# A change to a kernel

A Trainium2 kernel in Tile. Each change is traced through the code before it is run; then its result is given, and at the end why.

## The inputs

From the reference program:

~~~python
D_MODEL = 1024
BATCH = 1
SEQ = 2048
DEPTH = 1
N_META = 16
BLOCK = 128
WINDOW = 128
HEAD_DIM = 64
ATT_Q_HEADS = D_MODEL // HEAD_DIM
ATT_KV_HEADS = max(ATT_Q_HEADS // 8, 1)
ATT_GROUP = ATT_Q_HEADS // ATT_KV_HEADS
ATT_WIDTH = ATT_Q_HEADS * HEAD_DIM
ATT_KV_WIDTH = ATT_KV_HEADS * HEAD_DIM
ROPE_THETA = 10000.0
RWKV_HEAD = 64
RWKV_HEADS = D_MODEL // RWKV_HEAD
RWKV_WIDTH = RWKV_HEADS * RWKV_HEAD
DECAY_LORA = 64
ICLR_LORA = 64
RWKV_SHIFT_WIDTH = 3 * RWKV_WIDTH + DECAY_LORA + ICLR_LORA
RMS_EPS = 1e-6
GN_EPS = 64e-5
NEG_INF = -1e30
SPLIT_SIZES = (ATT_WIDTH, ATT_KV_WIDTH, ATT_KV_WIDTH, ATT_WIDTH, RWKV_WIDTH, RWKV_WIDTH, RWKV_WIDTH, DECAY_LORA, ICLR_LORA, RWKV_WIDTH, D_MODEL, D_MODEL)
IN_WIDTH = 2 * ATT_WIDTH + 2 * ATT_KV_WIDTH + 4 * RWKV_WIDTH + DECAY_LORA + ICLR_LORA + 2 * D_MODEL
kernel_name = 'hybrid_swa_sink_rwkv7_gated_merge'
_drawn_inputs = setup_inputs
def setup_inputs(seed: int = 0) -> dict:
    key = jax.random.key(seed)
    ks = jax.random.split(key, 20)
    f32 = jnp.float32
    def nrm(k, shape, s):
        return jax.random.normal(k, shape, f32) * s
    L = DEPTH
    return {
        'x': nrm(ks[0], (BATCH, SEQ, D_MODEL), 1.0),
        'meta_tokens': nrm(ks[1], (N_META, D_MODEL), 1.0),
        'norm_w': 1.0 + nrm(ks[2], (L, D_MODEL), 0.05),
        'w_in': nrm(ks[3], (L, D_MODEL, IN_WIDTH), D_MODEL ** -0.5),
        'att_sinks': nrm(ks[4], (L, ATT_Q_HEADS), 1.0),
        'rk_mu': jax.random.uniform(ks[5], (L, RWKV_SHIFT_WIDTH), f32, 0.0, 1.0),
        'rk_w0': jax.random.uniform(ks[6], (L, RWKV_WIDTH), f32, -6.0, -1.0),
        'rk_w2': nrm(ks[7], (L, DECAY_LORA, RWKV_WIDTH), 0.1),
        'rk_a0': nrm(ks[8], (L, RWKV_WIDTH), 0.5),
        'rk_a2': nrm(ks[9], (L, ICLR_LORA, RWKV_WIDTH), 0.5 * ICLR_LORA ** -0.5),
        'rk_k_k': 0.85 + nrm(ks[10], (L, RWKV_WIDTH), 0.05),
        'rk_k_a': 1.0 + nrm(ks[11], (L, RWKV_WIDTH), 0.05),
        'rk_r_k': nrm(ks[12], (L, RWKV_HEADS, RWKV_HEAD), 0.1),
        'rk_ln_w': 1.0 + nrm(ks[13], (L, RWKV_WIDTH), 0.05),
        'rk_ln_b': nrm(ks[14], (L, RWKV_WIDTH), 0.01),
        'w_branch_att': nrm(ks[15], (L, ATT_WIDTH, D_MODEL), ATT_WIDTH ** -0.5),
        'w_branch_rwkv': nrm(ks[16], (L, RWKV_WIDTH, D_MODEL), RWKV_WIDTH ** -0.5),
        'w_out': nrm(ks[17], (L, D_MODEL, D_MODEL), D_MODEL ** -0.5),
        'final_norm_w': 1.0 + nrm(ks[18], (D_MODEL,), 0.05),
    }
def setup_inputs(seed=0):
    import zlib
    import numpy as np
    out = dict(_drawn_inputs(seed))
    spreads = {}
    factors = {'att_sinks': 37.835,
     'rk_w2': 4.74,
     'rk_k_k': 10.205,
     'rk_k_a': 3.175,
     'rk_ln_w': 3.577,
     'rk_ln_b': 27.452}
    for name, (base, spread) in spreads.items():
        noise = np.random.default_rng([zlib.crc32(name.encode()), seed]).standard_normal(out[name].shape)
        drawn = base * np.exp(spread * noise) if base else spread * noise
        out[name] = __import__('jax').numpy.asarray(drawn.astype(out[name].dtype))
    for name, factor in factors.items():
        out[name] = (out[name] * factor).astype(out[name].dtype)
    return out
~~~

## The kernel

This version passes the check below. Parts that the changes do not touch are left out, as marked.

~~~python
import math
from contextlib import ExitStack
import numpy as np
import concourse.bass as bass
import concourse.tile as tile
from concourse import mybir
from concourse._compat import with_exitstack
F32 = mybir.dt.float32
F32R = mybir.dt.float32r
F16 = mybir.dt.float16
BF16 = mybir.dt.bfloat16
I32 = mybir.dt.int32
# ... lines 13 to 15 left out
PSUM = bass.MemoryType.PSUM
DRAM = bass.MemoryType.DRAM
P = 128
D = 1024
KT = D // P
SEQ = 2048
META = 16
T = SEQ + META
NH = 16
C = 64
CAP = 5 * C
GC = 9
# ... lines 28 to 39 left out
class K:
# ... lines 41 to 51 left out
    def constants(self, ctx):
        nc, tc, i = self.nc, self.tc, self.i
        c = ctx.enter_context(tc.tile_pool(name="const", bufs=1))
        self.cpool = c
        def ones(shape, name):
            t = c.tile(shape, F32, name=name, tag=name)
# ... lines 58 to 72 left out
        self.scan1 = c.tile([P, CAP], BF16, name="scan1", tag="scan1")
        nc.gpsimd.memset(self.scan1, 1.0)
        nc.gpsimd.memset(self.scan1.rearrange("p (c t) -> p c t", t=C)[:, :, 0:1], 0.0)
        with tc.tile_pool(name="par", bufs=1) as pool, tc.tile_pool(name="par_ps", bufs=1, space=PSUM) as pp:
            rows = pool.tile([P, P], F32, name="rows")
            nc.gpsimd.memset(rows, 0.0)
            mu = i["rk_mu"].rearrange("o (n p) -> (o n) p", p=P)
            nc.sync.dma_start(rows[0:25], mu)
            for n in ("w0", "a0", "k_k", "k_a", "ln_w", "ln_b"):
                nc.sync.dma_start(rows[PR[n]:PR[n] + 8], i["rk_" + n].rearrange("o (n p) -> (o n) p", p=P))
            nc.sync.dma_start(rows[PR["r_k"]:PR["r_k"] + 8], i["rk_r_k"].rearrange("o (n h) d -> (o n) (h d)", h=2))
            pt = pp.tile([P, P], F32, name="pt")
            self.tr(pt, rows, self.ident)
            self.par = c.tile([P, NPR], F32, name="par", tag="par")
            nc.vector.tensor_copy(self.par, pt[:, :NPR])
# ... lines 88 to 95 left out
        nc.gpsimd.memset(self.eps, 1e-6)
    def pcol(self, name, p):
        return self.par[:, PR[name] + p:PR[name] + p + 1]
    def fetch(self, key):
# ... lines 100 to 107 stand in the diff
        nc = self.nc
        if key not in self.wraw:
            self.fetch(key)
        raw = self.wraw[key][0]
        sc = self.wpool.tile([P, 8], F32, name="wsc", tag="wsc", bufs=8)
        for h in range(2):
            nc.vector.tensor_reduce(sc[:, h:h + 1], raw[:, 4 * h:4 * h + 4].rearrange("p k c -> p (k c)"), axis=AX.X,
# ... lines 115 to 117 left out
        all_ = self.wpool.tile([P, P], F32, name="wall", tag="wall", bufs=2)
        nc.sync.dma_start(row.rearrange("o p -> p o"), sc[:, 0:1])
        nc.sync.dma_start(all_, row.to_broadcast((P, P)))
        self.wraw[key] = raw, sc, all_
    def ready(self, key):
        nc = self.nc
        if key not in self.wraw or self.wraw[key][1] is None:
            self.measure(key)
        raw, sc, all_ = self.wraw.pop(key)
        e, sw, d, hd = (sc[:, j:j + 1] for j in range(2, 6))
        if key[0] in self.hd:
            hd = self.hd[key[0]][:, key[1]:key[1] + 1]
        nc.vector.tensor_reduce(e, all_, axis=AX.X, op=ALU.max)
        nc.vector.tensor_scalar(e.bitcast(I32), e.bitcast(I32), EXPONENT, None, op0=ALU.bitwise_and)
        nc.vector.tensor_scalar(e, e, 2.0 ** -64, None, op0=ALU.max)
        nc.vector.tensor_scalar(sw.bitcast(I32), e.bitcast(I32), -1.0, float((254 + 13) << 23), op0=ALU.mult,
# ... lines 134 to 143 stand in the diff
            nc.scalar.mul(raw[:, k:k + 4], raw[:, k:k + 4], sw)
        for k in range(0, KT, 4):
            nc.gpsimd.tensor_tensor(lo[:, k:k + 4], raw[:, k:k + 4], hi[:, k:k + 4], op=ALU.subtract)
        self.wready[key] = hi, lo, d, hd
    def w_in(self, name, p):
        key = name, p
        if key not in self.wready:
            self.ready(key)
        return self.wready.pop(key)
    def proj(self, out, w, c0, c1):
        hi, lo = w[:2]
        n = 0
        for k in range(KT):
            for a, b in ((hi, self.uh), (hi, self.ul), (lo, self.uh)):
                self.mm(out, lhsT=a[:, k], rhs=b[:, k, c0:c1], start=(n == 0), stop=(n == 3 * KT - 1))
                n += 1
            if k < KT - 1:
                yield c1 - c0
    def u_scale(self, ctx):
        nc, tc, i = self.nc, self.tc, self.i
        pool = ctx.enter_context(tc.tile_pool(name="u", bufs=1))
        self.uh = pool.tile([P, KT, 2 + T], F16, name="uh", tag="uh")
        self.ul = pool.tile([P, KT, 2 + T], F16, name="ul", tag="ul")
        self.ud = pool.tile([P, 1], F32, name="ud", tag="ud")
        self.hd = {n: self.cpool.tile([P, 8], F32, name="hd", tag="hd" + n) for n in ("ga", "gr")}
    def make_u(self):
        nc, tc, i = self.nc, self.tc, self.i
        p1, p2, ps = self.u1, self.u2, self.ups
        nw = p1.tile([P, D], F32, name="nw")
        nc.sync.dma_start(nw, i["norm_w"].to_broadcast((P, D)))
        sc = p1.tile([P, 4], F32, name="usc")
        e, us = sc[:, 1:2], sc[:, 2:3]
        nc.vector.tensor_reduce(sc[:, 0:1], nw, axis=AX.X, op=ALU.max, apply_absolute_value=True)
# ... lines 177 to 183 left out
        jobs = [(i["meta_tokens"], META, 2)]
        for b in range(SEQ // P):
            jobs.append((i["x"][0, b * P:(b + 1) * P, :], P, 2 + META + b * P))
        for src, n, c0 in jobs:
            x = p2.tile([P, D], F32, name="x", tag="x", bufs=3)
            nc.sync.dma_start(x[:n], src)
            sq = p2.tile([P, D], F32, name="sq", tag="sq")
            ss = p2.tile([P, 1], F32, name="ss", tag="ss")
            nc.scalar.activation(sq[:n], x[:n], AF.Square, accum_out=ss[:n])
# ... lines 193 to 195 left out
            for g in range(2):
                pt = ps.tile([P, 4, P], F32, name="pt", tag="pt")
                for k in range(4):
                    kk = 4 * g + k
                    self.tr(pt[:, k, :n], x[:n, kk * P:(kk + 1) * P], self.ident[:n, :n])
                h = self.uh[:, 4 * g:4 * g + 4, c0:c0 + n]
                nc.scalar.copy(h, pt[:, :, :n])
                nc.vector.tensor_tensor(self.ul[:, 4 * g:4 * g + 4, c0:c0 + n], pt[:, :, :n], h, op=ALU.subtract)
            yield
# ... lines 205 to 212 left out
        nc.scalar.activation(z[:, pad:pad + n], pz[:, 2:2 + n], AF.Identity, scale=mu[:, 1:2])
        nc.vector.scalar_tensor_tensor(z[:, pad:pad + n], pz[:, 1:1 + n], mu[:, 0:1], z[:, pad:pad + n], op0=ALU.mult,
                                       op1=ALU.add)
    def span(self, c, n):
# ... lines 217 to 223 stand in the diff
        todo = [(p, gi) for p in pairs for gi in range(len(groups))]
        self.wraw, self.wready = {}, {}
# ... lines 226 to 233 stand in the diff
                self.ups = c2.enter_context(tc.tile_pool(name="ups", bufs=3, space=PSUM))
                pq = c2.enter_context(tc.tile_pool(name="uq", bufs=3, space=PSUM))
                gen = self.make_u()
                have = 0
                w = mu = None
                jobs = []
                for grp in groups:
                    jobs += [("lo",) + x for x in grp]
                for c, n in [j[1:] for j in jobs]:
                    a, b, pad = self.span(c, n)
                    while have < b:
                        next(gen)
                        have = have + P if have else META
                        if w is None and have > META:
                            w = self.w_in("lo", 0)
                            mu = self.mus(w, 24, self.wpool)
# ... lines 250 to 252 left out
                    pz = pq.tile([P, 512], F32, name="pz", tag="pz")
                    for _ in self.proj(pz[:, :b - a + 2], w, a, b + 2):
                        pass
                    self.mix(lo[:, c * C:(c + n) * C], pz, b - a, pad, mu)
                for _ in gen:
                    pass
                nc.scalar.activation(lo[0:64], lo[0:64], AF.Tanh)
                for nm in ("ka", "va"):
                    w = self.w_in(nm, 0)
                    for s, (a, b) in enumerate([(0, META)] + [(META + 512 * s, META + 512 * s + 512) for s in range(4)]):
                        pz = pq.tile([P, 512], F32, name="pz", tag="pz")
                        for _ in self.proj(pz[:, :b - a], w, 2 + a, 2 + b):
                            pass
# ... lines 266 to 277 stand in the diff
            for _ in self.projections(todo[0][0], groups[todo[0][1]], w3, z):
                pass
            queue = list(fills)
            for n, p in enumerate(pairs):
                queue.insert(n * (len(fills) + len(pairs) - 3) // len(pairs), ("gr", p))
            steps = self.fill_steps(queue)
            n4 = len(groups)
            total = 4 * (len(queue) - min(len(fills), 3))
            done = 0
            prev = done_chain = None
            for s in range(len(todo) + 1):
# ... lines 289 to 302 stand in the diff
                         "gn": sum(n for _, n in groups[gi]), "z": z}
                    nxt = todo[s + 1][0] if gi == n4 - 1 and s + 1 < len(todo) else None
                    tracks.append((self.prepare(g), [1] * 17, 0.0, 0.45))
                    tracks.append((self.inverse(g), [8] + [1] * 32, 0.45, 1.0))
                    upto = total * (s + 1) // len(todo)
                    if gi == 0:
                        upto = max(upto, 4 * (queue.index(("gr", p)) + 1))
                    upto = max(done, upto)
                    n = upto - done
                    done = upto
                    work = n * KT * 512
                    proj = None
                    if s + 1 < len(todo):
                        p2, g2 = todo[s + 1]
                        proj = p2, groups[g2]
                        work += sum(3 * KT * (c * C + 2) for _, c in groups[g2])
# ... lines 319 to 330 stand in the diff
        if nxt is not None:
            self.ready(("k", nxt))
            self.fetch(("v", nxt))
# ... lines 334 to 336 left out
        for j in range(n + 1):
            if j == a:
                if nxt is not None:
                    w3 = self.w3next = self.w3(nxt)
                if proj:
                    yield from self.projections(*proj, w3, z)
            if j < n:
                for _ in range(KT):
                    yield next(steps)
# ... lines 346 to 349 left out
    def weave(self, filler, work, tracks):
        due = []
        for t, (gen, weights, a, b) in enumerate(tracks):
            x = 0
            for w in weights:
                due.append(((a + (b - a) * x / sum(weights)) * work, t, gen))
                x += w
        due = [(x, gen) for x, _, gen in sorted(due, key=lambda d: d[:2])]
        at = 0
        for f in filler:
            for cost in f:
                while due and due[0][0] <= at:
                    next(due.pop(0)[1], None)
                at += cost
        for _, gen in due:
            next(gen, None)
        for gen, *_ in tracks:
            for _ in gen:
                pass
    def w3(self, p):
        r = {}
        for n, (nm, mun) in enumerate((("k", "mu_k"), ("r", "mu_r"), ("v", "mu_v"))):
            w = self.w_in(nm, p)
            r[nm] = w, self.mus(w, PR[mun] + p, self.wpool)
        return r
    def projections(self, p, grp, w3, z):
        for c, n in grp:
            a, b, pad = self.span(c, n)
            for nm in "krv":
# ... lines 379 to 385 stand in the diff
    def fill_steps(self, tiles):
        nc = self.nc
        for n, (nm, m) in enumerate(tiles):
            w = self.w_in(nm, m)
            d, hd = w[2:]
            for s in range(4):
# ... lines 392 to 394 left out
                c0 = 2 + META + 512 * s
                pz = self.pq.tile([P, 512], F32, name="pz", tag="pz")
                yield from self.proj(pz, w, c0, c0 + 512)
                t = self.p2.tile([P, 512], F32, name="ft", tag="ft")
                if nm == "q":
                    nc.scalar.activation(t, pz, AF.Copy, scale=d)
                else:
                    nc.scalar.activation(t, pz, AF.Tanh, scale=hd)
                    if nm in self.hd:
                        nc.vector.scalar_tensor_tensor(t, t, 1.0, pz, op0=ALU.add, op1=ALU.mult)
                nc.sync.dma_start(self.s[nm][m * P:(m + 1) * P, 512 * s:512 * s + 512], t)
                yield 512
    def prepare(self, g):
# ... lines 408 to 414 stand in the diff
            nc.gpsimd.memset(S, 0.0)
        lw = self.lw
        AR = g["AR"] = p2.tile([P, GC, 2, C], F32, name="AR", tag="AR")
        Am = g["Am"] = p2.tile([P, GC, 2, P], F32, name="Am", tag="Am")
        BT = g["BT"] = p2.tile([P, GC, P], F32, name="BT", tag="BT")
# ... lines 420 to 426 stand in the diff
            w = n * C
            nc.scalar.activation(sq[:, off:off + w], z["k", p, c][:, :w], AF.Square, scale=self.pcol("k_k", p))
            blocks += [off + min(b, w - P) for b in range(0, w, P)]
# ... lines 430 to 440 stand in the diff
        yield
        for j in (0, 0, 0, 0, 0, 1, 1, 0, 0, 0, 1, 1, 1, 1, 1, 1):
            next(parts[j], None)
            yield
# ... lines 445 to 451 stand in the diff
                b = min(j + n * P, w - P)
                self.tr(out[:, b:b + P], x[:, 2 * n:2 * n + 2].rearrange("p b c -> p (b c)"), self.ident)
    def part(self, g, c, n):
        nc, tc, i, p2, px = self.nc, self.tc, self.i, self.p2, self.px
        p, g0, z, lo, lw = g["p"], g["g0"], g["z"], self.lo, self.lw
        AR, Am, BT, VS, bv, DC = (g[nm] for nm in ("AR", "Am", "BT", "VS", "bv", "DC"))
        cg = c - g0
        w = n * C
# ... lines 460 to 481 stand in the diff
        kp = tmp("kp")
        nc.gpsimd.tensor_scalar(kp[:, :w], ta[:, :w], self.hp[:, 16 + p:17 + p], self.hp[:, 24 + p:25 + p],
# ... lines 484 to 496 stand in the diff
        nc.vector.scalar_tensor_tensor(AR[:, cg:cg + n, 0, :], v3(y), -1.0, Dt[:, :n, 0:C], op0=ALU.mult,
                                       op1=ALU.mult)
        nc.gpsimd.tensor_tensor(AR[:, cg:cg + n, 1, :], v3(zr), Dt[:, :n, 1:C + 1], op=ALU.mult)
        t = tmp("ld")
        nc.vector.scalar_tensor_tensor(t[:, :w], zr[:, :w], self.pcol("r_k", p), kp[:, :w], op0=ALU.mult,
                                       op1=ALU.mult)
# ... lines 503 to 530 stand in the diff
                                op0=ALU.add)
        yield
# ... lines 533 to 539 stand in the diff
                    self.mm(pA[h][:, j - c1, :], lhsT=BK[hs, j], rhs=AR[hs, cg + j], start=True, stop=True)
            for h in range(2):
                nc.vector.tensor_tensor(Am[:, cg + c1:cg + c2, h, :], pA[h][:, :m, :],
                                        self.mA.unsqueeze(1).to_broadcast((P, m, P)), op=ALU.mult)
    def inverse(self, g):
        nc, p2, gn, Am = self.nc, self.p2, g["gn"], g["Am"]
        n = 4 * gn
        Q = P // n
        W = -(-32 // Q)
        d1 = self.dr.tile([4 * GC, 32, 32], F32, name="d1", tag="d1")
        d2 = self.dr.tile([4 * GC, 32, 32], F32, name="d2", tag="d2")
        TM = g["TM"] = p2.tile([P, 2 * GC, C], F32, name="TM", tag="TM")
        ni = 2 * gn
# ... lines 553 to 561 stand in the diff
        yield
        r = slice(0, Q * n)
        for j in range(31):
            m, k = j // Q + 1, 31 - j
            x = X[r, :m * k].rearrange("p (m k) -> p m k", k=k)
            nc.vector.tensor_tensor(x, Y[r, :m, j:j + 1].to_broadcast((Q * n, m, k)),
                                    M[r, j:j + 1, j + 1:32].to_broadcast((Q * n, m, k)), op=ALU.mult)
            nc.vector.tensor_tensor(Y[r, :m, j + 1:32], Y[r, :m, j + 1:32], x, op=ALU.add)
            yield
        for q in range(Q):
            w = -(-(32 - q) // Q)
            nc.sync.dma_start(d2[:n, q::Q, :], Y[q * n:(q + 1) * n, :w])
# ... lines 574 to 576 left out
    def chain_stages(self, g):
        return [1] * (3 * -(-g["gn"] // 8)) + [1, 1, 2] * g["gn"]
    def chain(self, g):
        nc, p2, px = self.nc, self.p2, self.px
        p, g0, gn, Am, TM, AR, VS, BT, DC, bv = (g[n] for n in ("p", "g0", "gn", "Am", "TM", "AR", "VS", "BT", "DC", "bv"))
        S = self.S[p]
        ni = 2 * gn
        for c1 in range(0, ni, 16):
            c2 = min(ni, c1 + 16)
            pt = px.tile([P, 16, 32], F32, name="pt", tag="tr")
            for j in range(c1, c2):
                self.tr(pt[0:32, j - c1, :], TM[0:32, j, 0:32], self.ident[0:32, 0:32])
            nc.scalar.copy(TM[64:96, c1:c2, 0:32], pt[0:32, :c2 - c1, :])
            yield
            pt = px.tile([P, 16, 32], F32, name="pt", tag="tr")
            for j in range(c1, c2):
                self.mm(pt[96:128, j - c1, :], lhsT=Am[64:96, j // 2, j % 2, 32:64],
                                 rhs=TM[64:96, j, 0:32], start=True, stop=True)
            nc.scalar.copy(TM[96:128, c1:c2, 32:64], pt[96:128, :c2 - c1, :])
            yield
            pt = px.tile([P, 16, 32], F32, name="pt", tag="tr")
            for j in range(c1, c2):
                self.mm(pt[0:32, j - c1, :], lhsT=TM[96:128, j, 32:64], rhs=TM[96:128, j, 0:32],
                                 start=True, stop=True)
            nc.scalar.copy(TM[0:32, c1:c2, 32:64], pt[0:32, :c2 - c1, :])
            yield
        for cg in range(gn):
            SD = p2.tile([P, P], F32, name="SD", tag="SD")
            with self.tc.high_priority():
                nc.scalar.mul(SD, S, DC[:, cg:cg + 1])
            G = px.tile([P, P], F32, name="G", tag="G")
            self.mm(G, lhsT=AR[:, cg], rhs=S, start=True, stop=False, skip_group_check=True)
# ... lines 609 to 615 left out
            yield
# ... lines 617 to 640 left out
                yt = g["yt"] = p2.tile([P, 4, 2, C], F32, name="yt", tag="yt", bufs=1)
# ... lines 642 to 650 left out
    def norm(self, g):
        nc, p2, px = self.nc, self.p2, self.px
        p, g0, gn, yt, bs, bv = (g[n] for n in ("p", "g0", "gn", "yt", "bs", "bv"))
        self.rsqrt_small(bs[:, :, 7], 64e-5, p2)
        c0 = (g0 + gn - 9) * C
        th = p2.tile([P, 512], F32, name="th", tag="ft")
        nc.sync.dma_start(th, self.s["gr"][p * P:(p + 1) * P, c0:c0 + 512])
        pt = px.tile([P, 4, P], F32, name="pt", tag="tr")
        nc.vector.scalar_tensor_tensor(bs[:, :, 6], bs[:, :, 6], -1.0, bs[:, :, 7], op0=ALU.mult, op1=ALU.mult)
        yh = yt.rearrange("p j h d -> p (j h) d")
        for c in (7, 6):
            nc.gpsimd.tensor_tensor(yh, yh, bs[:, :, c:c + 1].to_broadcast((P, 8, C)), op=(ALU.mult if c == 7 else ALU.add))
        yield
        for j in range(4):
            self.tr(pt[:, j, :], yt[:, j].rearrange("p h d -> p (h d)"), self.ident)
        y2 = yt.rearrange("p j h d -> p (j h d)")
        nc.vector.scalar_tensor_tensor(y2, pt.rearrange("p j t -> p (j t)"), self.pcol("ln_w", p),
                                       bv[:, (gn - 8) * C:gn * C], op0=ALU.mult, op1=ALU.add)
        nc.vector.scalar_tensor_tensor(th, y2, self.hd["gr"][:, p:p + 1], th, op0=ALU.mult, op1=ALU.mult)
        nc.sync.dma_start(self.s["rw"][p * P:(p + 1) * P, c0:c0 + 512], th)
# ... lines 671 to 682 left out
    def attention(self, ctx):
        nc, tc, i = self.nc, self.tc, self.i
        N, NB = 256, 2
        p1 = ctx.enter_context(tc.tile_pool(name="a1", bufs=1))
        p2 = ctx.enter_context(tc.tile_pool(name="a2", bufs=2))
        pss = ctx.enter_context(tc.tile_pool(name="ass", bufs=1, space=PSUM))
        pst = ctx.enter_context(tc.tile_pool(name="ast", bufs=1, space=PSUM))
# ... lines 690 to 715 left out
        def rope(src, r0, m, c0, n, cs):
            raw, rot = (p2.tile([P, 2, N], F32, name="ld" + str(j), tag="ld" + str(j), bufs=1) for j in range(2))
            raw, rot = raw[:, :m, :n], rot[:, :m, :n]
# ... lines 719 to 728 left out
        halves = [(h, slice(64 * h, 64 * h + 64), slice(64 - 64 * h, 128 - 64 * h)) for h in range(2)]
        def keys(a, n, cs, kh, kl, vt, first):
            raw = rope(self.s["ka"], 0, 1, a, n, cs)[:, 0]
# ... lines 732 to 746 left out
            def later():
                pt = pst.tile([P, 4, P], F32, name="pt", tag="pt")
# ... lines 749 to 767 left out
        def queries(seg, quad, w):
            c0, r0 = seg * N, quad * 2 * P
            raw = rope(self.s["q"], r0, 2, c0, N, w[3])
# ... lines 771 to 780 left out
        def scores(it):
# ... lines 782 to 799 left out
            mx, nm, sm, es, rc = (st[:, 4 * j:4 * j + 4] for j in range(5))
# ... lines 801 to 811 left out
        def turn(it):
            pt = pst.tile([P, 4, P], F32, name="pt", tag="pt")
            for j in range(4):
                self.tr(pt[:, j, :], it["m"][:, j, :], self.ident)
            pp = it["pp"] = p2.tile([P, 4, P], F32, name="pp", tag="pp")
            pc = it["pc"] = p2.tile([P, 4, P], F32, name="pc", tag="pc")
            nc.vector.tensor_tensor(pc, pt, mc.unsqueeze(1).to_broadcast((P, 4, P)), op=ALU.mult)
            nc.vector.tensor_tensor(pp, pt, mp.unsqueeze(1).to_broadcast((P, 4, P)), op=ALU.mult)
        def values(it):
# ... lines 821 to 828 left out
            for t in range(2):
                gb = g[:, t, bb * P:(bb + 1) * P]
                nc.vector.scalar_tensor_tensor(gb, o[:, t, :], self.hd["ga"][:, 2 * quad + t:2 * quad + t + 1], gb,
                                               op0=ALU.mult, op1=ALU.mult)
            if bb == NB - 1:
                c0, r0 = seg * N, quad * 2 * P
                nc.sync.dma_start(self.s["att"][r0:r0 + 2 * P, c0:c0 + N].rearrange("(t p) c -> p t c", p=P), g)
        w = window(0, None)
        nq = queries(0, 0, w)
        yield
        for f in w[4]:
            f()
        todo = [(seg, quad) for seg in range(SEQ // N) for quad in range(4)]
        its = []
        for n, (seg, quad) in enumerate(todo):
            for bb in range(NB):
                its.append({"seg": seg, "quad": quad, "bb": bb, "n": n})
        for t in range(len(its) + 3):
            it, last, last2 = (its[t - j] if 0 <= t - j < len(its) else None for j in (0, 2, 3))
            if last:
                turn(last)
                yield
            if it:
# ... lines 852 to 856 left out
                if n < len(todo):
                    new = todo[n][0] != it["seg"]
                    if it["bb"] == 0:
                        if new:
                            w = window(todo[n][0], w)
                        nq = queries(*todo[n], w)
# ... lines 863 to 865 left out
                yield
            if last2:
                if last2["bb"] == 0:
                    g = gate(last2["seg"], last2["quad"])
# ... lines 870 to 879 stand in the diff
        nc.scalar.copy(hi, raw)
        eng.tensor_tensor(lo, raw, hi.bitcast(F32), op=ALU.subtract)
# ... lines 882 to 890 stand in the diff
        w = self.i[name][0]
        if name == "w_out":
# ... lines 893 to 899 stand in the diff
            for a, b in ((ah, bh), (ah, bl), (al, bh)):
# ... lines 901 to 922 stand in the diff
                            nc.sync.dma_start(r, rs(self.s["mg"]))
                    pz = pq.tile([P, 256], F32, name="pz", tag="pz")
                    wh, wl = w[m]
                    yield from self.product(pz, [((wh[:, k], wl[:, k]), x[k]) for k in range(KT)])
                    if s == n - 1:
                        w[m] = self.load_w(m, nxt, nc.vector)
                    gj = g[:, m % 2]
                    nc.vector.scalar_tensor_tensor(gj, gj, 1.0, pz, op0=ALU.add, op1=ALU.mult)
                    if nm == "att":
# ... lines 932 to 938 stand in the diff
                            nx = self.load_x(self.s["att" if nm == "rw" else "mm"], 0, nc.gpsimd)
                x = nx
        self.last = x, w
    def output(self, ctx, out):
        nc, tc, i = self.nc, self.tc, self.i
        p1 = ctx.enter_context(tc.tile_pool(name="o1", bufs=1))
        p2 = ctx.enter_context(tc.tile_pool(name="o2", bufs=2))
        pq = ctx.enter_context(tc.tile_pool(name="oq", bufs=2, space=PSUM))
        fw = p1.tile([P, D], F32, name="fw")
# ... lines 948 to 950 left out
        for b in range(SEQ // P):
            if b % 2 == 0 and b:
                x = nx
            if b % 2 == 0 and b + 2 < SEQ // P:
                nx = self.load_x(self.s["mm"], b // 2 + 1, nc.gpsimd)
            bs = slice((b % 2) * P, (b % 2) * P + P)
            rows = slice(b * P, (b + 1) * P)
            xr = p2.tile([P, D], F32, name="xr", tag="xr")
            nc.sync.dma_start(xr, i["x"][0, rows, :])
            pz = pq.tile([P, 2, 512], F32, name="po", tag="po")
            for e in range(2):
                es = slice(512 * e, 512 * e + 512)
                for _ in self.product(pz[:, e], [((x[k][0][:, bs], x[k][1][:, bs]), (w[k][0][:, es], w[k][1][:, es]))
                                                 for k in range(KT)]):
                    pass
            nc.vector.scalar_tensor_tensor(xr, pz.rearrange("p e c -> p (e c)"), 0.5, xr, op0=ALU.mult, op1=ALU.add)
            ss = p2.tile([P, 1], F32, name="ss", tag="ss")
            nc.scalar.activation(pz.rearrange("p e c -> p (e c)"), xr, AF.Square, accum_out=ss)
            nc.scalar.activation(ss, ss, AF.Sqrt, bias=self.eps, scale=1.0 / D)
            nc.vector.reciprocal(ss, ss)
            nc.vector.scalar_tensor_tensor(xr, xr, ss, fw, op0=ALU.mult, op1=ALU.mult)
# ... lines 972 to 1000 stand in the diff
                    next(br)
        for _ in br:
            pass
        k.output(c2, out)
def rope_tables():
    inv = (1.0 / (np.float32(10000.0) ** (np.arange(32, dtype=np.float32) / np.float32(32)))).astype(np.float32)
    ang = np.arange(T, dtype=np.float32)[None, :] * inv[:, None]
    cos, sin = np.cos(ang).astype(np.float32), np.sin(ang).astype(np.float32)
    return np.stack([np.tile(cos, (4, 1)), np.concatenate([-sin, sin, -sin, sin])]).astype(np.float32)
_INS = ["x", "meta_tokens", "norm_w", "w_in", "att_sinks", "rk_mu", "rk_w0", "rk_w2", "rk_a0", "rk_a2", "rk_k_k",
        "rk_k_a", "rk_r_k", "rk_ln_w", "rk_ln_b", "w_branch_att", "w_branch_rwkv", "w_out", "final_norm_w"]
# ... lines 1012 to 1019 left out
def kernel(**inputs):
# ... lines 1021 to 1026 left out
    for name, a in given.items():
        arrays[f"in_{name}"] = a
        args[name] = nc.dram_tensor(f"in_{name}", a.shape, mybir.dt.from_np(a.dtype), kind="ExternalInput").ap()
    out = nc.dram_tensor("out", (SEQ, D), F32, kind="ExternalOutput").ap()
    with tile.TileContext(nc) as tc:
        hybrid(tc, args, out)
    r = _run(nc, [arrays], core_ids=[0])
    return np.asarray(r.results[0]["out"]).reshape(1, SEQ, D)
~~~

## The check

Each version is built for the chip and then run in the instruction-level simulator with its race detector on. The run must end, and the outputs must be finite and agree with the reference within bounds. A version can fail by a data race, a semaphore race, a deadlock, NaN or inf, wrong values, a read of memory that it has not written, or a refusal by the build. The simulator fills memory that was never written with NaN and refuses most reads of bytes that still belong to an earlier tile. Tile gives a tile its slot at its first write; tiles of one tag take their slots in the order in which the code first writes them, while other ready work may be reordered; a deadlock over slots is found when the kernel is built.

## Change 1, to the kernel above

~~~diff
--- before.py
+++ after.py
@@ -100,8 +100,10 @@
         nc = self.nc
         name, p = key
         c0 = COL[name] + p * P
-        raw = self.wpool.tile([P, KT, P], F32, name="wraw", tag="wraw" + ("3" if name in "krv" else ""),
-                              bufs=2 if name in "krv" else 1)
+        if name in "krv":
+            raw = self.w3pool.tile([P, KT, P], F32, name="wraw", tag="wraw", bufs=2)
+        else:
+            raw = self.wpool.tile([P, KT, P], F32, name="wraw", tag="wraw", bufs=1)
         nc.sync.dma_start(raw, self.i["w_in"][0, :, c0:c0 + P].rearrange("(k p) c -> p k c", p=P))
         self.wraw[key] = raw, None, None
     def measure(self, key):
@@ -134,10 +136,9 @@
                                 op1=ALU.add)
         nc.vector.tensor_scalar(d, e, self.ud, 2.0 ** -13, op0=ALU.mult, op1=ALU.mult)
         nc.vector.tensor_scalar(hd, d, 0.5, None, op0=ALU.mult)
-        tag = key[0] if key[0] in "krv" else "f"
-        bufs = 1 if tag in "krv" else 2
-        hi = self.wpool.tile([P, KT, P], F16, name="whi", tag="whi" + tag, bufs=bufs)
-        lo = self.wpool.tile([P, KT, P], F16, name="wlo", tag="wlo" + tag, bufs=bufs)
+        pool, tag = (self.w3pool, key[0]) if key[0] in "krv" else (self.wpool, "f")
+        hi = pool.tile([P, KT, P], F16, name="whi", tag="whi" + tag)
+        lo = pool.tile([P, KT, P], F16, name="wlo", tag="wlo" + tag)
         for k in range(0, KT, 4):
             nc.scalar.activation(hi[:, k:k + 4], raw[:, k:k + 4], AF.Copy, scale=sw)
         for k in range(0, KT, 4):
@@ -217,7 +218,7 @@
         if c == 0:
             return 0, META + (n - 1) * C, C - META
         return META + (c - 1) * C, META + (c + n - 1) * C, 0
-    def first(self, pairs, fills):
+    def first(self, pairs, fills, outer):
         nc, tc, i = self.nc, self.tc, self.i
         groups = [[(0, 5), (5, 4)]] + [[(c, 4), (c + 4, 4)] for c in (9, 17, 25)]
         pairs = list(pairs)
@@ -226,8 +227,10 @@
         with ExitStack() as ctx:
             self.wpool = ctx.enter_context(tc.tile_pool(name="w", bufs=2))
             self.wdr = ctx.enter_context(tc.tile_pool(name="wd", bufs=4, space=DRAM))
-            self.p1 = ctx.enter_context(tc.tile_pool(name="r1", bufs=1))
-            lo = self.lo = self.p1.tile([P, (T + C - META)], F32, name="lo")
+            right = ctx.enter_context(ExitStack())
+            self.p3 = right.enter_context(tc.tile_pool(name="r3", bufs=2, side="right"))
+            self.w3pool = right.enter_context(tc.tile_pool(name="w3", bufs=1, side="right"))
+            lo = self.lo = self.p3.tile([P, (T + C - META)], F32, name="lo", tag="lo", bufs=1)
             with ExitStack() as c2:
                 self.u1 = c2.enter_context(tc.tile_pool(name="u1", bufs=1))
                 self.u2 = c2.enter_context(tc.tile_pool(name="u2", bufs=2))
@@ -266,12 +269,11 @@
                         t = self.u2.tile([P, 512], F32, name="t", tag="t")
                         nc.scalar.activation(t[:, :b - a], pz[:, :b - a], AF.Copy, scale=w[2])
                         nc.sync.dma_start(self.s[nm][:, a:b], t[:, :b - a])
-            if not pairs:
-                return
             self.p2 = ctx.enter_context(tc.tile_pool(name="r2", bufs=2))
             self.dr = ctx.enter_context(tc.tile_pool(name="rd", bufs=2, space=DRAM))
             self.pq = ctx.enter_context(tc.tile_pool(name="rq", bufs=2, space=PSUM))
             self.px = ctx.enter_context(tc.tile_pool(name="rx", bufs=1, space=PSUM))
+            self.pa = right.enter_context(tc.tile_pool(name="ra", bufs=3, space=PSUM, side="right"))
             z = {}
             self.pin = True
             w3 = self.w3(pairs[0])
@@ -289,14 +291,19 @@
                 filler, work = [], 0
                 tracks = []
                 if done_chain is not None:
-                    tracks.append((self.norm(done_chain), [1, 1], 0.08, 0.3))
+                    tracks.append((self.norm(done_chain), [1, 1], *((0.01, 0.1) if s == len(todo) else (0.08, 0.3))))
                     done_chain = None
                 if prev is not None:
-                    tracks.append((self.chain(prev), self.chain_stages(prev), 0.3, 1.0))
+                    a, b = (0.1, 0.82) if s == len(todo) else (0.3, 1.0)
+                    tracks.append((self.chain(prev), self.chain_stages(prev), a, b))
                     done_chain = prev
                 if s == len(todo):
-                    filler = [steps]
-                    work = (4 * len(queue) - done) * KT * 512
+                    right.close()
+                    tracks.append((self.begin(outer), [1] * (3 + 2), 0.1, 0.6))
+                    tracks.append((self.norm(prev), [1, 1], 0.82 + 0.03, 0.82 + 0.1))
+                    self.br = self.branches(outer)
+                    filler = [steps, self.units(3 * KT)]
+                    work = (4 * len(queue) - done) * KT * 512 + 3 * KT * 768
                 else:
                     p, gi = todo[s]
                     g = {"p": p, "gi": gi, "chunks": groups[gi], "g0": groups[gi][0][0],
@@ -319,12 +326,13 @@
                     soon = todo[s + 2][0] if gi == n4 - 2 and s + 2 < len(todo) else None
                     filler = [self.mixed(steps, n, proj, nxt, w3, z, soon)]
                 self.weave(filler, work, tracks)
-                if s == len(todo):
-                    for _ in self.norm(prev):
-                        pass
                 if s < len(todo):
                     w3 = self.w3next
                     prev = g
+    def units(self, n):
+        for _ in range(n):
+            next(self.br)
+            yield 768
     def mixed(self, steps, n, proj, nxt, w3, z, soon):
         self.w3next = w3
         a = max(n - 1, (n + 1) // 2)
@@ -379,7 +387,7 @@
                 w, mu = w3[nm]
                 pz = self.pq.tile([P, 512], F32, name="pz", tag="pz")
                 yield from self.proj(pz[:, :b - a + 2], w, a, b + 2)
-                zt = self.p2.tile([P, CAP], F32, name="z" + nm, tag="z" + nm, bufs=3)
+                zt = self.p3.tile([P, CAP], F32, name="z" + nm, tag="z" + nm, bufs=3)
                 self.mix(zt, pz, b - a, pad, mu)
                 z[nm, p, c] = zt
                 yield b - a + 2
@@ -408,7 +416,7 @@
         nc, tc, i, p2, px = self.nc, self.tc, self.i, self.p2, self.px
         p, g0, gn, z, lo = g["p"], g["g0"], g["gn"], g["z"], self.lo
         if g["gi"] == 0:
-            lw = self.lw = p2.tile([P, P], F32, name="lw", tag="lw")
+            lw = self.lw = self.p3.tile([P, P], F32, name="lw", tag="lw")
             nc.sync.dma_start(lw[0:64], i["rk_w2"][0, :, p * P:(p + 1) * P])
             nc.sync.dma_start(lw[64:128], i["rk_a2"][0, :, p * P:(p + 1) * P])
             S = self.S[p] = p2.tile([P, P], F32, name="S", tag="S")
@@ -420,7 +428,7 @@
         VS = g["VS"] = p2.tile([P, GC, P], F32, name="VS", tag="VS")
         bv = g["bv"] = p2.tile([P, GC * C], F32, name="bv", tag="bv")
         DC = g["DC"] = p2.tile([P, GC], F32, name="DC", tag="DC")
-        sq = p2.tile([P, GC * C], F32, name="sq", tag="BK", bufs=1)
+        sq = self.p3.tile([P, GC * C], F32, name="sq", tag="BK", bufs=1)
         off = 0
         blocks = []
         for c, n in g["chunks"]:
@@ -430,11 +438,11 @@
             off += w
         parts = [self.part(g, c, n) for c, n in g["chunks"]]
         nb = 2 * len(blocks)
-        pa = px.tile([P, 512], F32, name="pa", tag="aux", bufs=3)
+        pa = self.pa.tile([P, 512], F32, name="pa", tag="aux")
         for j, b in enumerate(blocks):
             for r in (0, 64):
                 self.mm(pa[r:r + 64, 2 * j:2 * j + 2], lhsT=sq[:, b + r:b + r + 64], rhs=self.two, start=True, stop=True)
-        y = p2.tile([P, 10], F32, name="yn", tag="yn")
+        y = self.p3.tile([P, 10], F32, name="yn", tag="yn")
         nc.vector.tensor_scalar(y[:, :nb], pa[:, :nb], 1e-24, None, op0=ALU.max)
         self.rsqrt_small(y[:, :nb], 0.0, p2)
         g["y"] = [y[:, :nb - 4], y[:, nb - 4:nb]]
@@ -445,7 +453,7 @@
     def heads(self, out, v, w, tags):
         for j in range(0, w, 2 * P):
             nb = min(2, -(-(w - j) // P))
-            x = self.p2.tile([P, CAP], F32, name="hx", tag=tags.pop(0), bufs=1)
+            x = self.p3.tile([P, CAP], F32, name="hx", tag=tags.pop(0), bufs=1)
             x = x[:, :nb * P].rearrange("p (b c) -> p b c", c=C)
             self.nc.scalar.copy(x, v[:, j // 64:j // 64 + 2 * nb].unsqueeze(2).to_broadcast((P, 2 * nb, C)))
             for n in range(nb):
@@ -460,22 +468,22 @@
         v3 = lambda t: t[:, :w].rearrange("p (c t) -> p c t", t=C)
         zk, zr, zv = (z[nm, p, c] for nm in "krv")
         def tmp(nm, bufs=1):
-            return p2.tile([P, CAP], F32, name=nm, tag=nm, bufs=bufs)
-        pa = px.tile([P, 512], F32, name="pa", tag="aux", bufs=3)
+            return self.p3.tile([P, CAP], F32, name=nm, tag=nm, bufs=bufs)
+        pa = self.pa.tile([P, 512], F32, name="pa", tag="aux")
         self.mm(pa[:, :w], lhsT=lw[0:64], rhs=lo[0:64, c * C:c * C + w], start=True, stop=True)
         ld = tmp("ld")
         nc.scalar.activation(ld[:, :w], pa[:, :w], AF.Tanh, bias=self.hp[:, p:p + 1], scale=0.5)
         nc.gpsimd.tensor_scalar(ld[:, :w], ld[:, :w], -0.5 * DECAY, -0.5 * DECAY, op0=ALU.mult, op1=ALU.add)
         L = tmp("L")
         nc.vector.tensor_tensor_scan(L[:, :w], self.scan1[:, :w], ld[:, :w], 0.0, op0=ALU.mult, op1=ALU.add)
-        Dt = p2.tile([P, CAP // C, C + 1], F32, name="Dt", tag="Dt", bufs=1)
+        Dt = self.p3.tile([P, CAP // C, C + 1], F32, name="Dt", tag="Dt", bufs=1)
         nc.gpsimd.memset(Dt[:, :, 0:1], 1.0)
         nc.scalar.activation(Dt[:, :n, 1:C + 1], v3(L), AF.Exp)
         nc.vector.tensor_copy(DC[:, cg:cg + n].unsqueeze(2), Dt[:, :n, C:C + 1])
         Di = tmp("Di")
         nc.scalar.activation(Di[:, :w], L[:, :w], AF.Exp, scale=-1.0)
         yield
-        pa = px.tile([P, 512], F32, name="pa", tag="aux", bufs=3)
+        pa = self.pa.tile([P, 512], F32, name="pa", tag="aux")
         self.mm(pa[:, :w], lhsT=lw[64:128], rhs=lo[64:128, c * C:c * C + w], start=True, stop=True)
         ta = tmp("ta")
         nc.scalar.activation(ta[:, :w], pa[:, :w], AF.Tanh, bias=self.hp[:, 8 + p:9 + p], scale=0.5)
@@ -484,13 +492,13 @@
                                 op0=ALU.mult, op1=ALU.add)
         nc.gpsimd.tensor_scalar(ta[:, :w], ta[:, :w], 0.5, 0.5, op0=ALU.mult, op1=ALU.add)
         yield
-        pa = px.tile([P, 512], F32, name="pa", tag="aux", bufs=3)
+        pa = self.pa.tile([P, 512], F32, name="pa", tag="aux")
         self.heads(pa, g["y"][c > g0], w, ["L", "BK"])
         y = tmp("L")
         nc.vector.scalar_tensor_tensor(y[:, :w], zk[:, :w], self.pcol("k_k", p), pa[:, :w], op0=ALU.mult,
                                        op1=ALU.mult)
         nc.vector.tensor_tensor(kp[:, :w], kp[:, :w], zk[:, :w], op=ALU.mult)
-        BK = p2.tile([P, CAP // C, 2, C], F32, name="BK", tag="BK", bufs=1)
+        BK = self.p3.tile([P, CAP // C, 2, C], F32, name="BK", tag="BK", bufs=1)
         nc.vector.tensor_tensor(BK[:, :n, 0, :], v3(kp), v3(Di), op=ALU.mult)
         nc.gpsimd.tensor_tensor(ta[:, :w], ta[:, :w], Di[:, :w], op=ALU.mult)
         nc.vector.tensor_tensor(BK[:, :n, 1, :], v3(y), v3(ta), op=ALU.mult)
@@ -503,28 +511,28 @@
         yield
         for c1 in range(0, n, 4):
             c2 = min(n, c1 + 4)
-            pt = px.tile([P, 4, P], F32, name="pt", tag="aux", bufs=3)
+            pt = self.pa.tile([P, 4, P], F32, name="pt", tag="aux")
             for j in range(c1, c2):
                 self.tr(pt[0:64, j - c1, :], zv[:, j * C:(j + 1) * C], self.ident)
             nc.scalar.copy(VS[0:64, cg + c1:cg + c2, :], pt[0:64, :c2 - c1, :])
         yield
         nb = -(-w // P)
-        pa = px.tile([P, 512], F32, name="pa", tag="aux", bufs=3)
+        pa = self.pa.tile([P, 512], F32, name="pa", tag="aux")
         for j in range(nb):
             b = min(j * P, w - P)
             for r in (0, 64):
                 self.mm(pa[r:r + 64, 2 * j:2 * j + 2], lhsT=t[:, b + r:b + r + 64], rhs=self.two, start=True, stop=True)
-        bn = p2.tile([P, 6], F32, name="bn", tag="bn")
+        bn = self.p3.tile([P, 6], F32, name="bn", tag="bn")
         nc.vector.tensor_copy(bn[:, :2 * nb], pa[:, :2 * nb])
         yield
         for c1 in range(0, n, 4):
             c2 = min(n, c1 + 4)
-            pt = px.tile([P, 4, P], F32, name="pt", tag="aux", bufs=3)
+            pt = self.pa.tile([P, 4, P], F32, name="pt", tag="aux")
             for j in range(c1, c2):
                 self.tr(pt[:, j - c1, :], BK[:, j], self.ident)
             nc.scalar.copy(BT[:, cg + c1:cg + c2, :], pt[:, :c2 - c1, :])
         yield
-        pa = px.tile([P, 512], F32, name="pa", tag="aux", bufs=3)
+        pa = self.pa.tile([P, 512], F32, name="pa", tag="aux")
         self.heads(pa, bn, w, ["L", "ld"])
         nc.vector.tensor_tensor(bv[:, cg * C:cg * C + w], pa[:, :w], zv[:, :w], op=ALU.mult)
         nc.gpsimd.tensor_scalar(bv[:, cg * C:cg * C + w], bv[:, cg * C:cg * C + w], self.pcol("ln_b", p), None,
@@ -533,7 +541,7 @@
         for c1 in range(0, n, 4):
             c2 = min(n, c1 + 4)
             m = c2 - c1
-            pA = [px.tile([P, 4, P], F32, name="pA", tag="aux", bufs=3) for _ in range(2)]
+            pA = [self.pa.tile([P, 4, P], F32, name="pA", tag="aux") for _ in range(2)]
             for j in range(c1, c2):
                 for h in range(2):
                     hs = slice(64 * h, 64 * h + 64)
@@ -553,9 +561,9 @@
         for b in range(2):
             nc.sync.dma_start(d1[b * ni:b * ni + ni].rearrange("c s t -> s c t"),
                               Am[64 + 32 * b:96 + 32 * b, :gn, :, 32 * b:32 * b + 32].rearrange("s c h t -> s (c h) t"))
-        M = p2.tile([P, 32, 32], F32, name="M", tag="M", bufs=1)
-        Y = p2.tile([P, 11, 32], F32, name="Y", tag="Y", bufs=1)[:, :W]
-        X = p2.tile([P, 11 * 31], F32, name="X", tag="X", bufs=1)
+        M = self.p3.tile([P, 32, 32], F32, name="M", tag="M", bufs=1)
+        Y = self.p3.tile([P, 11, 32], F32, name="Y", tag="Y", bufs=1)[:, :W]
+        X = self.p3.tile([P, 11 * 31], F32, name="X", tag="X", bufs=1)
         for q in range(Q):
             nc.sync.dma_start(M[q * n:(q + 1) * n], d1[:n])
         nc.sync.dma_start(Y, self.i["unit"][Q - 3, :, :W * 32].rearrange("p (w t) -> p w t", t=32))
@@ -870,10 +878,9 @@
                 last2["g"] = g
                 values(last2)
                 yield
-    def load_split(self, src, shape, name, bufs, eng):
+    def load_split(self, src, shape, name, pool, bufs, eng):
         nc = self.nc
-        pool = self.b2
-        raw = pool.tile(shape, F32, name="raw", tag="raw" + name, bufs=2)
+        raw = pool.tile(shape, F32, name="raw", tag="raw", bufs=2)
         nc.sync.dma_start(raw, src)
         hi = pool.tile(shape, F32R, name=name + "h", tag=name + "h", bufs=bufs)
         lo = pool.tile(shape, F32R, name=name + "l", tag=name + "l", bufs=bufs)
@@ -882,9 +889,11 @@
         return hi, lo
     def load_x(self, src, s, eng):
         r = []
+        pool = self.bpools[self.nx % 2]
+        self.nx += 1
         for h in range(2):
             hi, lo = self.load_split(src[h * 512:h * 512 + 512, s * 256:s * 256 + 256].rearrange("(k p) c -> p k c", p=P),
-                                     [P, 4, 256], "x", 4, eng)
+                                     [P, 4, 256], "x", pool, 2, eng)
             r += [(hi[:, k], lo[:, k]) for k in range(4)]
         return r
     def load_w(self, m, name, eng):
@@ -893,7 +902,8 @@
             src = w[m * P:(m + 1) * P, :].rearrange("p (k c) -> p k c", c=P)
         else:
             src = w[:, m * P:(m + 1) * P].rearrange("(k p) c -> p k c", p=P)
-        return self.load_split(src, [P, KT, P], "w", 8, eng)
+        early = m < 3
+        return self.load_split(src, [P, KT, P], "w", self.bpools[0 if early else 1], 3 if early else 8 - 3, eng)
     def product(self, out, pairs):
         n, last = 0, 3 * len(pairs) - 1
         for (ah, al), (bh, bl) in pairs:
@@ -901,22 +911,34 @@
                 self.mm(out, lhsT=a, rhs=b, start=(n == 0), stop=(n == last))
                 n += 1
             yield
-    def branches(self, ctx):
+    def begin(self, outer):
+        nc, tc = self.nc, self.tc
+        self.bpools = [outer.enter_context(tc.tile_pool(name="b1", bufs=2, side="right"))]
+        self.bq = outer.enter_context(tc.tile_pool(name="bq", bufs=3, space=PSUM, side="right"))
+        self.nx = 0
+        self.bw = [self.load_w(0, "w_branch_rwkv", nc.gpsimd)]
+        yield
+        self.bx = self.load_x(self.s["rw"], 0, nc.gpsimd)
+        yield
+        for m in range(1, 3):
+            self.bw.append(self.load_w(m, "w_branch_rwkv", nc.gpsimd))
+            yield
+    def branches(self, outer):
         nc, tc, i = self.nc, self.tc, self.i
-        p2 = self.b2 = ctx.enter_context(tc.tile_pool(name="b2", bufs=2))
-        pq = ctx.enter_context(tc.tile_pool(name="bq", bufs=3, space=PSUM))
-        w = [self.load_w(0, "w_branch_rwkv", nc.vector)]
-        x = self.load_x(self.s["rw"], 0, nc.vector)
-        w += [self.load_w(m, "w_branch_rwkv", nc.vector) for m in range(1, 8)]
-        yield
+        w, x = self.bw, self.bx
+        p1, pq = self.bpools[0], self.bq
         n = SEQ // 256
         for nm, nxt, gate, dst in (("rw", "w_branch_att", "mr", "mg"), ("att", "w_out", "ma", "mm")):
             for s in range(n):
                 cs = slice(s * 256, s * 256 + 256)
                 for m in range(8):
+                    if m == len(w):
+                        p2 = outer.enter_context(tc.tile_pool(name="b2", bufs=2))
+                        self.bpools.append(p2)
+                        w += [self.load_w(j, "w_branch_rwkv", nc.vector) for j in range(3, 8)]
                     if m % 2 == 0:
                         rs = lambda t, m=m: t[m * P:(m + 2) * P, cs].rearrange("(j p) c -> p j c", p=P)
-                        g = p2.tile([P, 2, 256], F32, name="g", tag="g")
+                        g = p1.tile([P, 2, 256], F32, name="g", tag="g")
                         nc.sync.dma_start(g, rs(self.s[gate]))
                         if nm == "att":
                             r = p2.tile([P, 2, 256], F32, name="r", tag="r")
@@ -932,7 +954,7 @@
                         nc.vector.tensor_tensor(gj, gj, r[:, m % 2], op=ALU.add)
                     if m % 2:
                         nc.sync.dma_start(rs(self.s[dst]), g)
-                    if m == 1:
+                    if m == 3:
                         if s + 1 < n:
                             nx = self.load_x(self.s[nm], s + 1, nc.gpsimd)
                         else:
@@ -972,29 +994,24 @@
             nc.sync.dma_start(out[rows, :], xr)
 SCRATCH = {n: D for n in ("q", "ga", "gr", "ma", "mr", "att", "rw", "mg", "mm")}
 @with_exitstack
-def hybrid(ctx: ExitStack, tc: tile.TileContext, ins, out, pairs=range(8), parts=("att", "rw", "gates", "merge"),
-           halves=(0, 1), scratch=None):
+def hybrid(ctx: ExitStack, tc: tile.TileContext, ins, out):
     dp = ctx.enter_context(tc.tile_pool(name="dram", bufs=1, space=DRAM))
-    s = dict(scratch or {})
+    s = {}
     for n, rows in list(SCRATCH.items()) + [("ka", P), ("va", P)]:
-        if n not in s:
-            s[n] = dp.tile([rows, SEQ if n in SCRATCH else T], F32, name="s_" + n, tag="s_" + n)
+        s[n] = dp.tile([rows, SEQ if n in SCRATCH else T], F32, name="s_" + n, tag="s_" + n)
     k = K(tc, ins, s)
     k.constants(ctx)
     with ExitStack() as c2:
-        k.S = {}
-        k.u_scale(c2)
-        fills = [(n, m) for n in ("q", "ga", "mr", "ma") for m in range(8)] if "gates" in parts else []
-        k.first(pairs if "rw" in parts else [], fills)
-    if "merge" not in parts:
-        return
-    with ExitStack() as c2:
-        br = k.branches(c2)
+        with ExitStack() as c1:
+            k.S = {}
+            k.u_scale(c1)
+            k.first(range(8), [(n, m) for n in ("q", "ga", "mr", "ma") for m in range(8)], c2)
+        br = k.br
+        next(br)
         with ExitStack() as c3:
             att = k.attention(c3)
-            next(br)
             next(att)
-            for _ in range(8 * KT):
+            for _ in range(40):
                 next(br)
             for _ in att:
                 for _ in range(4):
~~~

### Trace

1. Hunks in order.
- `fetch`/`ready`: the k, r, v raw and split weights move to `w3pool` (raw 2 slots, `whi`/`wlo` 1 each); the others stay in `wpool`, where tag "f" takes the pool default of 2.
- `first`: gains `outer`; adds right-side pools `r3`, `w3`, and `ra` (3 PSUM banks); `lo` moves to `r3`; the `if not pairs` exit goes.
- The last trip closes `right`, then runs `begin`, `norm(prev)` and 24 branch units inside the weave.
- `projections`, `prepare`, `heads`, `part`, `inverse`: temporaries move from `p2` to `p3`, and "aux" PSUM tiles from `px` to `pa`.
- `load_split`, `load_x`, `load_w`: two pools, one "raw" tag per pool, x alternating by `self.nx`, weights m<3 in pool 0.
- `branches`: split into `begin` and the rest; `b2` opens at `m == len(w)`; the x prefetch moves from m=1 to m=3.
- `hybrid`: arguments go, new nesting, 40 steps instead of 64.

2. Does `name in "krv"` catch other keys by substring? The names used are lo, ka, va, q, ga, gr, mr, ma, k, r, v. None but the last three is a substring of "krv", so `wpool` serves the rest. Slot counts equal the removed ones (`bufs=1` for k, r, v, 2 for "f"). `w3pool` is opened before `c2`, so it exists before any fetch.

3. PSUM. Removed: "aux" with 3 slots in `px`. Added: `ra` with `bufs=3`, one tag "aux"; each [P,512] or [P,4,P] F32 tile is exactly 2 KiB, one bank. The total is unchanged. After `right.close()`, `bq` takes 3 banks on the same side, replacing the 3 freed. In the output phase `oq` holds two 4 KiB tiles, 4 banks, plus 3 makes 7 of 8.

4. Is anything from a closed right pool still needed when `right.close()` runs at s=32? At that trip the live tracks are `norm(done_chain)`, `chain(prev)`, `begin`, `norm(prev)` and the fills. `chain` unpacks `Am, TM, AR, VS, BT, DC, bv` and `S`; the printed allocations of all of these remain `p2.tile`. `SD` and `yt` are `p2`, PSUM there is `px`. Fills use `self.pq`, `self.p2` "ft" and `wpool` tag "f". Readers of `lo`, `z`, `lw`, `M`, `Y`, `X` are in `part`, `projections`, `inverse`, all drained by the weave of s=31. Some chain lines (617 to 640) are left out; nothing printed there names a moved buffer.

5. Pool nesting. Left order: w, then r2, then PSUM pools; right order: r3, w3, and ra. `right.close()` pops the right side in reverse. `b1` and `bq` then enter `outer` on the right, while `first`'s left pools close on return and `u` closes with `c1`. `b2` is on the left: it must open only after `c1` closes. `units(3 * KT)` makes 24 `next` calls; `product` yields once per pair, 8 per m, so the 24th stops at the last yield of m=2. `m == len(w)` with 3 is reached by the `next(br)` placed after `c1`, before `c3`. `b2` therefore opens below the attention pools and closes after them.

6. Space. `b1`: weights 3·2·4 KiB = 24, raw 8, x 16, g 4, so 52 KiB. `r3` plus `w3` freed: lo 8.25, z 11.25, lw 1, BK 2.5, five temporaries 6.25, Dt 1.3, M/Y/X 6.7, weights 20, about 57 KiB. In the attention phase `b2` is 40+8+16+4 = 68, with `b1` 120 KiB; the old pool was 64+16+32+8 = 120. No growth.

7. Is `self.bw` complete before the first unit? At s=32 the pending fills are 12 steps, 12·8·512 = 49152, and units add 24·768 = 18432: work 67584. Units begin at 0.727. `begin` is due at 0.1, 0.2, 0.3, 0.4, 0.5: w0, x, w1, w2, end. `weave` pops dues before that point, so `self.bw`, `self.bx` and `self.bq` exist.

8. Does `begin` read unwritten `s["rw"]`? It reads columns 0:256 of all rows. Group 0 has g0=0, gn=9, so `norm` writes columns 0:512; pair 7's group 0 (s=28) is chained at 29 and normed at 30. The next x (256:512) is read after `first`. The gate rows `s["mr"]` read in m=0 and m=2 were written by `steps`, which `filler = [steps, self.units(3 * KT)]` exhausts first.

9. Can `norm(prev)` run ahead of its chain? Chain weights: 3 + 24 = 27 dues in 0.1 to 0.82; norm at 0.85 and 0.90, sorted by position. Since `[1, 1, 2] * g["gn"]` counts three segments per chunk, all 27 are traced before 0.85, provided the left-out yields match that list. `yt` has `bufs=1`: `norm(done_chain)` is due at 0.01 and 0.055, before the chain's 0.1, so the old `yt` is read out first. `th` (tag "ft", 2 slots) is followed by at most one fill tile between its two stages.

10. x rotation: `load_x` fills 2 tiles per tag in one pool of 2 slots. Load 0 goes to b1; load 1 at s=0, m=3, just after `bpools.append(p2)`; load 2 (s=1) to b1, whose readers ended at s=0, m=7. There are 17 loads in `begin` and `branches` together, the last (index 16) in b1; output's first, 17, goes to b2 and 18, at b=2, to b1 after b=0 and 1 read it. No live x is overwritten.

11. Weights: three in b1, five in b2; `w[m] = self.load_w(m, nxt, nc.vector)` follows product m at s=7, so the oldest slot is always the one just read. "raw" is 4 KiB for both shapes. GpSimd subtracts SBUF operands only, which suits the Trainium skill's PSUM rule that GpSimd has no PSUM access.

12. Does a branch read `s["att"]` before attention writes it? Branch steps before the attention loop: 24+1+40 = 65, then 4 per attention yield, about 12 per item. Segment q is written near 65+12(8q+11). Segment 0: about 197, loaded after 480. Segment 1: 293 against 544. Segment 7: 869 against 928. Moving the load to m=3 makes this looser. Total 65+768 = 833 is below 1024, so `next(br)` does not run out. `r` uses `p2` only when `nm == "att"`, long after it is bound.

13. Weighing: no fault was found. The riskiest new access is `begin` writing b1 over the freed r3/w3 bytes while the last chain runs; it is closed by none of the chain's operands being in r3 or w3, with Tile ordering reuse of the slots. Residual doubt lies in left-out lines that may name a removed pool. The forecast is a pass.

Verdict before the run: it passes the check (chance of passing: 82 in 100).

### Result

The version passed the check.

## Why change 1 passed

A near version deadlocked:

~~~text
DeadlockException: Deadlock detected!
Tile whi_29261 (needed by I-29263, InstActivation from kernel.py::143) is waiting for a slot of tag 'whif' of pool 'w' (bufs=2); all of that tag's slots are held by whi_28690, whi_29029.
Tile g_29779 (needed by I-29780, InstDMACopy from kernel.py::942) is waiting for a slot of tag 'g' (without tag= or offset=, a tile's tag is its name) of pool 'b1' (bufs=2); all of that tag's slots are held by g_29470, g_29573.
Tile yt_29002 (needed by I-29004, InstTensorCopy from kernel.py::652) is waiting for a slot of tag 'yt' (without tag= or offset=, a tile's tag is its name) of pool 'r2' (bufs=1); all of that tag's slots are held by yt_28472.
[cut]
~~~

From that version to this one:

~~~diff
--- before.py
+++ after.py
@@ -292,8 +292,8 @@
                 tracks = []
                 if done_chain is not None:
-                    tracks.append((self.norm(done_chain), [1, 1], 0.08, 0.3))
+                    tracks.append((self.norm(done_chain), [1, 1], *((0.01, 0.1) if s == len(todo) else (0.08, 0.3))))
                     done_chain = None
                 if prev is not None:
-                    a, b = (0.02, 0.82) if s == len(todo) else (0.3, 1.0)
+                    a, b = (0.1, 0.82) if s == len(todo) else (0.3, 1.0)
                     tracks.append((self.chain(prev), self.chain_stages(prev), a, b))
                     done_chain = prev
~~~

The tightest place is `yt`, which has `bufs=1`. On the last trip `norm(done_chain)` still reads the old `yt` in its second stage (`self.tr(pt[:, j, :], yt[:, j]...)`, then the write to `y2`), while `chain(prev)` writes a new one. Tile hands out a tag's slots in code order, and `self.pin = True` keeps the matmuls and transposes in program order, so tracing that second stage before the new first write keeps its transposes from waiting behind the chain's matmuls here. Here `(0.01, 0.1)` puts the norm stages at 0.01 and 0.055, and `a, b = (0.1, 0.82)` starts the chain afterwards.

In the near version the norm stages fell at 0.08 and 0.19, with the chain starting at 0.02. Its weights sum to 3 + 32 = 35, so its dues are about 0.0229 apart per unit of weight. Seven chain resumptions precede 0.19: three opening stages, all of chunk 0, and the first of chunk 1. The message agrees: `yt_29002` waits for the one slot held by `yt_28472`, whose last readers came later in the code. Its waits on `whif` and `g` are likely knock-on; the cycle is cut off. Only these lines differ. On the other trips `(0.08, 0.3)` ahead of `(0.3, 1.0)` gives the same protection.

The rule is the stated slot order plus this code. The build found the deadlock, so no program existed.

On a chip. No chip run of this version is shown, and a pass in the simulator leaves that open.

The trace in hindsight. Step 9 decided it: "due at 0.01 and 0.055, before the chain's 0.1", tied to `bufs=1`.

Step 9 also says "norm at 0.85 and 0.90"; the second due is 0.85 + 0.07/2 = 0.885. The last chain due, about 0.779, still precedes both.

Step 4 says the readers "are in `part`, `projections`, `inverse`"; `prepare` reads `z["k", p, c]` too, `first` reads `lo` in its `Tanh`, and `projections` writes `z`. All are drained before `right.close()`.

Step 12 counts 12 steps for every trip, the shorter first and last ones included, so its 869 for segment 7 exceeds its own total of 833. By the printed yields the last segment is written by 833, which only widens the margin to 928.

Step 9 rested on left-out chain yields, and step 4 on left-out chain lines; the pass settles these and step 13's doubt about a removed pool for the build and simulator only.

To carry over. When generators are woven by fractions and share a single-slot tag, compute each stage's due point and check that the old tile's last reader is traced before the new tile's first write.
